# A change to a kernel

A Trainium2 kernel in raw Bass. Each change is traced through the code before it is run; then its result is given, and at the end why.

## The inputs

From the reference program:

~~~python
D_MODEL = 1024
BATCH = 1
SEQ = 128
DEPTH = 2
DEC_BATCH = 1
DEC_SEQ = 1024
PAST_LEN = 128
GRID_W = 64
N_MIXERS = 2
EXPAND = 2
D_INNER = EXPAND * D_MODEL
N_HEADS = 8
HEAD_DIM = D_INNER // (2 * N_HEADS)
V_DIM = 2 * HEAD_DIM
AXIS_DIM = HEAD_DIM // 2
ROPE_BASE = 10000.0
N_FOURIER_GROUPS = 8
FOURIER_GROUP_DIM = D_INNER // N_FOURIER_GROUPS
N_FOURIER_LAYERS = (DEPTH + 1) // 2
N_ATTN_LAYERS = DEPTH // 2
Q_BLOCK = 128
EPS = 1e-6
LAMBDA_STD = 0.1
kernel_name = 'hybrid_fnet_diffattn_dit_step'
_drawn_inputs = setup_inputs
def setup_inputs(seed: int = 0) -> dict:
    key = jax.random.key(seed)
    ks = jax.random.split(key, 19)
    nrm = jax.random.normal
    f32 = jnp.float32
    return {
        'x_prompt': nrm(ks[0], (BATCH, SEQ, D_MODEL), f32),
        'x_sample': nrm(ks[1], (DEC_BATCH, DEC_SEQ, D_MODEL), f32),
        'cache_k': nrm(ks[2], (DEC_BATCH, N_ATTN_LAYERS, PAST_LEN, N_HEADS, 2 * HEAD_DIM), f32),
        'cache_v': nrm(ks[3], (DEC_BATCH, N_ATTN_LAYERS, PAST_LEN, N_HEADS, V_DIM), f32),
        'c': nrm(ks[4], (DEC_BATCH, D_MODEL), f32),
        'c_ctx': nrm(ks[5], (D_MODEL,), f32),
        'norm_g': 1.0 + 0.01 * nrm(ks[6], (DEPTH, D_MODEL), f32),
        'w_ada': 0.5 * D_MODEL ** -0.5 * nrm(ks[7], (DEPTH, D_MODEL, 3 * D_MODEL), f32),
        'b_ada': 0.01 * nrm(ks[8], (DEPTH, 3 * D_MODEL), f32),
        'w_in_fourier': D_MODEL ** -0.5 * nrm(ks[9], (N_FOURIER_LAYERS, D_MODEL, 2 * D_INNER), f32),
        'w_out_fourier': D_INNER ** -0.5 * nrm(ks[10], (N_FOURIER_LAYERS, D_INNER, D_MODEL), f32),
        'w_in_attn': D_MODEL ** -0.5 * nrm(ks[11], (N_ATTN_LAYERS, D_MODEL, 4 * D_INNER), f32),
        'w_out_attn': D_INNER ** -0.5 * nrm(ks[12], (N_ATTN_LAYERS, D_INNER, D_MODEL), f32),
        'lam_q1': LAMBDA_STD * nrm(ks[13], (N_ATTN_LAYERS, HEAD_DIM), f32),
        'lam_k1': LAMBDA_STD * nrm(ks[14], (N_ATTN_LAYERS, HEAD_DIM), f32),
        'lam_q2': LAMBDA_STD * nrm(ks[15], (N_ATTN_LAYERS, HEAD_DIM), f32),
        'lam_k2': LAMBDA_STD * nrm(ks[16], (N_ATTN_LAYERS, HEAD_DIM), f32),
        'subln_g': 1.0 + 0.01 * nrm(ks[17], (N_ATTN_LAYERS, V_DIM), f32),
        'final_norm_g': 1.0 + 0.01 * nrm(ks[18], (D_MODEL,), f32),
    }
def setup_inputs(seed=0):
    import zlib
    import numpy as np
    out = dict(_drawn_inputs(seed))
    spreads = {}
    factors = {'cache_k': 7.531,
     'cache_v': 6.55,
     'norm_g': 5.907,
     'b_ada': 4.032,
     'lam_q1': 64.0,
     'lam_k1': 64.0,
     'lam_q2': 7.231,
     'lam_k2': 7.907,
     'subln_g': 63.831,
     'final_norm_g': 32.638}
    for name, (base, spread) in spreads.items():
        noise = np.random.default_rng([zlib.crc32(name.encode()), seed]).standard_normal(out[name].shape)
        drawn = base * np.exp(spread * noise) if base else spread * noise
        out[name] = __import__('jax').numpy.asarray(drawn.astype(out[name].dtype))
    for name, factor in factors.items():
        out[name] = (out[name] * factor).astype(out[name].dtype)
    return out
~~~

## The kernel

This version passes the check below. Parts that the changes do not touch are left out, as marked.

~~~python
import math
from contextlib import ExitStack
import numpy as np
import concourse.bass as bass
from concourse import mybir
F32 = mybir.dt.float32
F32R = mybir.dt.float32r
ALU = mybir.AluOpType
ACT = mybir.ActivationFunctionType
AX = mybir.AxisListType
P = 128
D = 1024
DT = D // P
NS = 1024
NP = 128
T = NS + NP
CH = 384
NCH = T // CH
TT = T // P
H = 8
E = 2048
ET = E // P
UC = 256
# ... lines 24 to 26 left out
QUAD = 4 * P
HIGH = 168448
SLOTS = 578
SPEC = 580
# ... lines 31 to 35 left out
BANK = 512
def split3(ap):
    return ap.rearrange("p (a b) -> p a b", a=NCH)
def passes(w_hi, w_lo, x_hi, x_lo):
    return ((w_hi, x_hi), (w_hi, x_lo), (w_lo, x_hi))
class Shared:
    def own(self, semaphore):
        self.semaphores.append(semaphore)
        return semaphore
    def close_stage(self, nc):
        for semaphore in self.semaphores:
            nc.gpsimd.sem_clear(semaphore)
        for semaphore in self.cleared:
            nc.release_semaphore(semaphore)
        self.semaphores, self.cleared = [], self.semaphores
class InverseRms:
    def __init__(self, sh, sem, ps, name, first, stop, sum_bank, banks):
        self.sh, self.ps, self.first, self.stop, self.sum_bank, self.banks = sh, ps, first, stop, sum_bank, banks
        self.summed, self.rooted, self.inverted, self.spread, self.done = (
            sem(f"{name}_rms_{n}") for n in ("summed", "rooted", "inverted", "spread", "done"))
    def factor(self):
        return self.sh.rms[:, self.first:self.stop]
    def sums(self, pe):
        for t in range(self.first, self.stop):
            mm = pe.matmul(self.ps[:, self.sum_bank, t:t + 1], self.sh.ss[:, t * P:(t + 1) * P], self.sh.ones[:, 0:1],
                           start=(t == self.first), stop=True, skip_group_check=True)
        mm.then_inc(self.summed, 1)
    def turns(self, pe):
        pe.wait_ge(self.inverted, 1)
        for t in range(self.first, self.stop):
            bank, at = self.banks[(t - self.first) // NCH], t % NCH
            mm = pe.transpose(self.ps[:, bank, at * P:(at + 1) * P], self.sh.rms[:, t:t + 1].to_broadcast([P, P]), self.sh.ident[:, :])
            if at == NCH - 1:
                mm.then_inc(self.spread, 1)
    def root(self, act):
        act.wait_ge(self.summed, 1)
        act.activation(self.factor(), self.ps[:, self.sum_bank, self.first:self.stop], ACT.Sqrt, bias=self.sh.eps[:, 0:1],
                       scale=1.0 / D).then_inc(self.rooted, 1)
    def copies(self, act):
        for k, bank in enumerate(self.banks):
            c = self.first // NCH + k
            act.wait_ge(self.spread, k + 1)
            act.copy(self.sh.ss[:, c * CH:(c + 1) * CH], self.ps[:, bank, 0:CH]).then_inc(self.done, 1)
    def invert(self, dve):
        dve.wait_ge(self.rooted, 1)
        dve.reciprocal(self.factor(), self.factor()).then_inc(self.inverted, 1)
class HeadTiles:
    def __init__(self, nc, sh, q_d, k_d, past_k, v_d, past_v, g_d, y_d):
        self.q_d, self.k_d, self.past_k, self.g_d, self.y_d = q_d, k_d, past_k, g_d, y_d
        self.v_d, self.past_v = v_d, past_v
        self.q, self.k, at = [], [], sh.base
# ... lines 87 to 98 left out
    def load(self, eng, n, s, half):
        arrived = self.arrived[s][half]
        for part in range(2):
            q, k = self.q[s][part][:, half, :].bitcast(F32), self.k[s][part][:, half, :].bitcast(F32)
            eng.dma_start(q, self.q_d[part][n, half][:, 0:NS]).then_inc(arrived, 16)
            eng.dma_start(k[:, 0:NS], self.k_d[part][n, half][:, 0:NS]).then_inc(arrived, 16)
            eng.dma_start(k[:, NS:KEYS], self.past_k[part][n, half]).then_inc(arrived, 16)
    def load_values(self, eng, n, s):
        for part in range(2):
# ... lines 108 to 110 left out
class ProjectTiles:
    def __init__(self, nc, sh, w_src):
        def tile(name, shape, offset, dt=F32R):
            return nc.alloc_sbuf_tensor_at(f"p1_{name}", shape, dt, offset=sh.base + offset)
        self.w_src = w_src
# ... lines 116 to 119 left out
        at = {(0, 1): (73728, 79872), (0, 0): (86016, 104448), (1, 0): (92160, 110592), (1, 1): (98304, 116736)}
        self.quarter = {key: tuple(tile(f"h{key[0]}{key[1]}_{part}", [P, DT // 2, CH], offset)
                                   for part, offset in zip(("hi", "lo"), offsets)) for key, offsets in at.items()}
        self.w_raw = tile("w_raw", [P, 2, DT * UC], 122880, F32)
        self.w = [[tile(f"w{s}_{part}", [P, DT, UC], offset + 8192 * k) for k, part in enumerate(("hi", "lo"))]
                  for s, offset in enumerate((139264, 49152))]
# ... lines 126 to 129 left out
        self.w_hi_done, self.w_lo_done = (nc.alloc_semaphore(f"p1_{n}") for n in ("w_hi_done", "w_lo_done"))
# ... lines 131 to 138 left out
    def load_x(self, eng, x_src, c):
        tok = slice(c * CH, (c + 1) * CH)
        into = self.x_late[:, :, :] if c == NCH - 1 else self.x[:, :, tok]
        eng.dma_start(into, x_src.rearrange("d p t -> p d t")[:, :, tok]).then_inc(self.x_in[c], 16)
    def load_w(self, eng, n):
        eng.dma_start(self.w_raw[:, n % 2, :], self.w_src[n]).then_inc(self.raw_in[n % 2], 16)
    def raw(self, n):
        return self.w_raw[:, n % 2, :].rearrange("p (d c) -> p d c", c=UC)
    def split_hi(self, act, n, b, s=0, rows=slice(0, DT)):
        cols = slice(b * P, (b + 1) * P)
        act.wait_ge(self.raw_in[n % 2], 16 * (n // 2) + 16)
        act.copy(self.w[s][0][:, rows, cols], self.raw(n)[:, rows, cols]).then_inc(self.w_hi_done, 1)
    def split_lo(self, dve, n, b, count, s=0, rows=slice(0, DT)):
        cols = slice(b * P, (b + 1) * P)
        dve.wait_ge(self.w_hi_done, count)
        dve.tensor_tensor(self.w[s][1][:, rows, cols], self.raw(n)[:, rows, cols],
                          self.w[s][0][:, rows, cols].bitcast(F32), ALU.subtract).then_inc(self.w_lo_done, 1)
class OutTiles:
# ... lines 157 to 165 stand in the diff
        early = tile("x_early", [P, 6, CH], 194560)
        late = tile("x_late", [P, 2, CH], 186368)
        self.x = [early[:, d, :] for d in range(6)] + [late[:, d, :] for d in range(2)]
        self.sq = tile("sq", [P, CH], 203776)
# ... lines 170 to 201 stand in the diff
        act.wait_ge(self.w_in[e], 16)
        for ds in self.AHEAD_D:
            act.copy(self.w[:, ds, 0, e, :], self.raw(e, ds)).then_inc(self.ahead_hi, 1)
    def ahead_w_lo(self, dve, e):
        for k, ds in enumerate(self.AHEAD_D):
            dve.wait_ge(self.ahead_hi, 2 * e + k + 1)
            dve.tensor_tensor(self.w[:, ds, 1, e, :], self.raw(e, ds), self.w[:, ds, 0, e, :].bitcast(F32),
# ... lines 209 to 227 stand in the diff
        self.ps = ps
        self.x = nc.alloc_sbuf_tensor_at("f_x", [P, DT, XW], F32, offset=sh.base + 152384)
        self.w_raw = nc.alloc_sbuf_tensor_at("f_w_raw", [P, 3, 2, QUAD], F32, offset=sh.base + 36992)
        early = lambda name, width, offset, dt: nc.alloc_sbuf_tensor_at(f"f_early_{name}", [P, 2, width], dt, offset=sh.base + offset)
# ... lines 232 to 234 left out
        self.stored = [nc.alloc_semaphore(f"p0_stored{s}") for s in range(2)]
        self.raw_in = [nc.alloc_semaphore(f"f_raw_in{s}") for s in range(3)]
# ... lines 237 to 239 left out
    def load_w(self, eng, w_u, j, q, d):
        eng.dma_start(self.w_raw[:, j % 3].rearrange("p a b -> p (a b)"), w_u[q, d]).then_inc(self.raw_in[j % 3], 16)
def modulated_gate(nc, sh, fold, x_in, cond, w_ada, b_ada, norm_g, lam_in, subln, final_g, ident, w_src, g_d, w_u):
    with ExitStack() as ctx:
        def at(name, shape, offset, dt=F32):
            return nc.alloc_sbuf_tensor_at(f"g_{name}", shape, dt, offset=sh.base + offset)
        def sem(name):
            return sh.own(nc.alloc_semaphore(f"g_{name}"))
        wada0 = at("wada0", [P, DT, 2 * D], 0)
        sq = at("sq", [P, 2, T], 189376)
# ... lines 250 to 256 left out
        w_raw = at("w_raw", [P, 2, DT * UC], 90336)
        w_hi = at("w_hi", [P, 2, DT, UC], 106720, F32R)
        w_lo = at("w_lo", [P, 2, DT, UC], 123104, F32R)
        stage = at("stage", [P, 2, T], 139488)
# ... lines 261 to 269 left out
        ps = fold.ps
# ... lines 271 to 302 left out
        stored = fold.stored
# ... lines 304 to 724 left out
def project(nc, sh, tiles, x_src, x_stored, rope, out, kept_d, past, ahead, heads):
# ... lines 726 to 744 left out
    with ExitStack() as ctx:
        def at(name, shape, offset, dt=F32):
            return nc.alloc_sbuf_tensor_at(f"p1_{name}", shape, dt, offset=sh.base + offset)
        def sem(name):
            return sh.own(nc.alloc_semaphore(f"p1_{name}"))
# ... lines 750 to 775 left out
        ps = ctx.enter_context(nc.psum_tensor("p1_ps", [P, 8, BANK], F32))
# ... lines 777 to 787 left out
        for semaphore in x_stored:
            sh.own(semaphore)
        raw_in = [sh.own(semaphore) for semaphore in tiles.raw_in]
        w_hi_done, w_lo_done = sh.own(tiles.w_hi_done), sh.own(tiles.w_lo_done)
# ... lines 792 to 812 left out
            sem(f"own_{n}") for n in ("hi", "lo", "multiplied", "squared", "logged", "rooted", "factor", "scaled",
                                      "back", "gated"))
# ... lines 815 to 1198 left out
        def _(dve):
# ... lines 1200 to 1363 left out
            for j in range(H):
                p = j % 2
                def next_lo():
                    n = UNITS + j + 1
                    dve.wait_ge(w_hi_done, v_ready(j + 1))
                    dve.tensor_tensor(tiles.w[1 - p][1][:].rearrange("p d c -> p (d c)"), tiles.w_raw[:, n % 2, :],
                                      tiles.w[1 - p][0][:].rearrange("p d c -> p (d c)").bitcast(F32), ALU.subtract).then_inc(w_lo_done, 1)
                for at, t in enumerate(ORDER):
                    if at == 4 and j + 1 < H:
                        next_lo()
                    dve.wait_ge(v_hi_done, j * TT + at + 1)
# ... lines 1375 to 1381 stand in the diff
            return nc.alloc_sbuf_tensor_at(f"f_{name}", shape, dt, offset=offset)
        def size(shape):
            return 4 * math.prod(shape[1:])
        def own(name, shape, dt=F32):
            offset = (free[0] + 31) // 32 * 32
            free[0] = offset + size(shape)
            return at(name, shape, dt, offset), offset
        def sem(name):
            return sh.own(nc.alloc_semaphore(f"f_{name}"))
# ... lines 1391 to 1393 left out
        hp_lo, _ = own("hp_lo", [P, DT, SLOTS], F32R)
        free[0] += size([P, 3, 2, QUAD])
        w_raw = fold.w_raw
        w_sum, _ = own("w_sum", [P, 2, QUAD])
        w_hi, _ = own("w_hi", [P, 3, QUAD], F32R)
        w_lo, _ = own("w_lo", [P, 3, QUAD], F32R)
        free[0] += 8768
        hm_hi, hm_at = own("hm_hi", [P, DT, SLOTS], F32R)
        hm_lo, _ = own("hm_lo", [P, DT, SLOTS], F32R)
        u_hi, u_lo, u_at = [], [], []
        for q in range(2):
            for name, into in (("u_hi", u_hi), ("u_lo", u_lo)):
                tile, offset = own(f"{name}{q}", [P, 2, TILE5, QUAD], F32R)
                into.append(tile)
                u_at.append(offset)
        ny_raw, _ = own("ny_raw", [P, DT * H])
        ny_hi, _ = own("ny_hi", [P, DT, H], F32R)
        ny_lo, _ = own("ny_lo", [P, DT, H], F32R)
        un_hi, _ = own("un_hi", [P, TILE5, P], F32R)
        un_lo, _ = own("un_lo", [P, TILE5, P], F32R)
        ny_rows, _ = own("ny_rows", [H, SLOTS])
        late = [hm_at]
        def aliased(name, shape, dt=F32):
            offset = (late[0] + 31) // 32 * 32
            late[0] = offset + size(shape)
            return at(name, shape, dt, offset)
        tok_raw = aliased("tok_raw", [P, TOKC])
        chan_raw = aliased("chan_raw", [P, CHANC])
        tok_hi = aliased("tok_hi", [P, TOKC], F32R)
        tok_lo = aliased("tok_lo", [P, TOKC], F32R)
        chan_hi = aliased("chan_hi", [P, 4, P], F32R)
# ... lines 1425 to 1431 stand in the diff
        y = aliased("y", [P, 2, 2, T])
        g = aliased("g", [P, 3, 2, T])
        ps = fold.ps
        raw_in = [sh.own(semaphore) for semaphore in fold.raw_in]
# ... lines 1436 to 1442 left out
        w_hi_done = sem("w_hi_done")
        w_lo_done = sem("w_lo_done")
# ... lines 1445 to 1453 left out
        const_lo = sem("const_lo")
        tok_done = sem("tok_done")
# ... lines 1456 to 1461 stand in the diff
        g_in = [sem(f"g_in{s}") for s in range(3)]
        y_out = [nc.alloc_semaphore(f"f_y_out{s}") for s in range(2)]
        sh.heads_stored = [(semaphore, 16 * H // 2) for semaphore in y_out]
        for semaphore in fold.stored:
            sh.own(semaphore)
        BLOCKS = [(0, 0), (0, 1), (1, 1), (1, 0)]
        CHUNKS = len(BLOCKS) * DT
        BANKS = len(BLOCKS) * TILE5
# ... lines 1470 to 1492 left out
        first_piece = {}
        count = 0
# ... lines 1495 to 1504 left out
        def _(sp):
            def load_w(j):
                q = BLOCKS[j // DT][0]
                sp.wait_ge(w_summed, j - 4)
                fold.load_w(sp, w_u, j, q, j % DT)
# ... lines 1510 to 1523 left out
            for s in range(2):
                sp.dma_start(g[:, s], g_d[s]).then_inc(g_in[s], 16)
            sp.wait_ge(spec_lo, first_piece[H] + 2)
            for n in range(2):
                load_row(n)
            sp.dma_start(g[:, 2], g_d[2]).then_inc(g_in[2], 16)
            for n in range(H):
                s = n % 2
                if n + 2 < H:
                    sp.wait_ge(chan_done, n + 1)
# ... lines 1534 to 1542 stand in the diff
        def _(pe):
            for j in range(1, CHUNKS):
# ... lines 1545 to 1550 left out
                else:
                    pe.wait_ge(w_lo_done, j - 1)
# ... lines 1553 to 1555 left out
                for t in range(TILE5):
                    bank = TILE5 * b + t
# ... lines 1558 to 1581 left out
            def tokens(n):
                q, at_col = n // 4, (n % 4) * P
                for k, (what, part) in enumerate(pieces(n)):
# ... lines 1585 to 1588 left out
                    order = [f"{kind}0", f"{kind}1", f"{kind}4"] if part == 0 else [f"{kind}2", f"{kind}3"]
                    for m, name in enumerate(order):
                        t = int(name[1])
                        if n == H:
                            hi, lo = (x[0:rows(t), t, :] for x in (un_hi, un_lo))
                        else:
                            hi, lo = (x[q][0:rows(t), what == "B", t, at_col:at_col + P] for x in (u_hi, u_lo))
# ... lines 1596 to 1601 left out
            def spectra(n):
                s = n % 2
                pe.wait_ge(spec_lo, first_piece[n] + 4)
                pe.wait_ge(row_in[s], 32 * (n // 2) + 32)
                if n >= 2:
                    pe.wait_ge(gated, n - 1)
# ... lines 1608 to 1612 left out
                for near in range(2):
                    bank = 3 + 2 * s + near
# ... lines 1615 to 1623 stand in the diff
                    for m in range(2):
                        for p, (a, tile) in enumerate(passes(chan_hi[:, near + 2 * m, :], chan_lo[:, near + 2 * m, :], ab_hi, ab_lo)):
                            mm = pe.matmul(ps[:, 7, 68 * near:68 * near + 68], a, tile[:, s, m, 256:324],
                                           start=(m == 0 and p == 0), stop=(m == 1 and p == 2), skip_group_check=True)
                mm.then_inc(chan_done, 1)
            tokens(0)
            turn_ny()
            pe.wait_ge(bank_lo, BANKS + 1)
            tokens(H)
            tokens(1)
            for n in range(H):
# ... lines 1635 to 1640 stand in the diff
            pool.memset(un_lo[:].bitcast(F32), 0.0).then_inc(zeroed, 1)
        @block.scalar
        def _(act):
            def weights_hi(j):
# ... lines 1645 to 1647 left out
                act.copy(w_hi[:, j % 3, :], w_sum[:, j % 2, :]).then_inc(w_hi_done, 1)
            def rows_hi(k):
                h_hi = (hp_hi, hm_hi)[k // DT]
                act.copy(h_hi[:, k % DT, :], fold.rows(k)).then_inc(fold_hi, 1)
# ... lines 1652 to 1693 left out
            def spectrum_hi(n):
                for k, (what, part) in enumerate(pieces(n)):
                    piece = first_piece[n] + k
                    act.wait_ge(tok_done, piece + 1)
# ... lines 1698 to 1703 left out
                    act.copy(into, ps[0:held, piece % 3, 0:wide]).then_inc(spec_hi, 1)
            for n in UNITS:
# ... lines 1706 to 1711 stand in the diff
            def step(op):
                done[0] += 1
                op.then_inc(gate_step, 1)
            def settle():
                dve.wait_ge(gate_step, done[0])
            def weights_sum(j):
                dve.wait_ge(raw_in[j % 3], 16 * (j // 3) + 16)
                if j >= 4:
                    dve.wait_ge(w_lo_done, j - 3)
# ... lines 1721 to 1775 left out
            def spectrum_lo(n, k):
                what, part = pieces(n)[k]
                piece = first_piece[n] + k
                dve.wait_ge(spec_hi, piece + 1)
                span, wide = spectrum_at(part), width(what, part)
                if n == H:
                    into, hi, held = an_lo[0:H, span], an_hi[0:H, span], H
                else:
                    held = P - (what == "B")
                    into, hi = (x[0:held, n % 2, int(what == "B"), span] for x in (ab_lo, ab_hi))
                dve.tensor_tensor(into, ps[0:held, piece % 3, 0:wide], hi.bitcast(F32), ALU.subtract).then_inc(spec_lo, 1)
            def gate(n):
                s = n % 2
                f, fc = ps[:, 3 + 2 * s:5 + 2 * s, :].rearrange("p a b -> p (a b)"), ps[:, 7, :]
                ya, yb, ga, gb = y[:, s, 0, :], y[:, s, 1, :], g[:, n % 3, 0, :], g[:, n % 3, 1, :]
                def pair(x, begin, step, take):
# ... lines 1792 to 1805 stand in the diff
                step(dve.tensor_tensor(yb[:, NS:T:127], fc[:, 2:135:132], gb[:, NS:T:127], ALU.mult))
                settle()
                dve.tensor_tensor(ya[0:1, NS + 64:T], fc[0:1, 3:67], ga[0:1, NS + 64:T], ALU.mult)
                dve.tensor_tensor(yb[0:1, NS + 64:T], fc[0:1, 71:135], gb[0:1, NS + 64:T], ALU.mult)
                dve.tensor_tensor(yb[0:1, NS:NS + 1], fc[0:1, 70:71], gb[0:1, NS:NS + 1], ALU.mult)
# ... lines 1811 to 1819 stand in the diff
                    spectrum_lo(n + 2, 2)
                settle()
                dve.tensor_tensor(ya[0:1, 512:767], f[0:1, 1:256], ga[0:1, 512:767], ALU.mult)
                dve.tensor_tensor(ya[0:1, 768:NS], f[0:1, 256:512], ga[0:1, 768:NS], ALU.mult)
                dve.tensor_tensor(yb[0:1, 512:NS], f[0:1, 512:NS], gb[0:1, 512:NS], ALU.mult).then_inc(gated, 1)
                if n + 2 < H:
                    spectrum_lo(n + 2, 3)
            for n in UNITS[:3]:
                for k in range(len(pieces(n))):
# ... lines 1829 to 1854 stand in the diff
        x_out = tiles.x_out
        if y_out is not None:
            for semaphore in x_out:
                sh.own(semaphore)
        w_hi_done, w_lo_done, y_hi_done, y_lo_done = (
            sh.own(semaphore) for semaphore in (tiles.w_hi_done, tiles.w_lo_done, tiles.y_hi_done, tiles.y_lo_done))
        e_done = sem("e_done")
        tile_done = sem("tile_done")
        x_in = [sem(f"x_in{d}") for d in range(DT)]
# ... lines 1864 to 1881 stand in the diff
        @block.sync
# ... lines 1883 to 1889 stand in the diff
                    sp.wait_ge(semaphore, count)
                sp.wait_ge(y_lo_done, k - NR + 1)
                tiles.load_y(sp, y_src, k, c, e)
# ... lines 1893 to 1909 stand in the diff
                for d in range(DT):
                    sp.wait_ge(x_done, DT * c + d + 1)
                    sp.dma_start(x_dst[d][:, chunk(c)], x[d]).then_inc(x_out[d], 16)
# ... lines 1913 to 1930 left out
            else:
                for d in range(DT):
# ... lines 1933 to 1936 left out
                    if d == 6:
                        sp.wait_ge(tile_done, DT * LAST + 6)
                        for n in range(2):
                            following.load_w(sp, n)
                    sp.wait_ge(x_done, DT * LAST + d + 1)
                    sp.dma_start(x_dst[d][:, chunk(LAST)], x[d]).then_inc(x_out[d], 16)
        @block.tensor
# ... lines 1944 to 1957 stand in the diff
                        if e == 0 and c > 0:
                            pe.wait_ge(x_done, DT * (c - 1) + d + 1)
                        mm = products(d, e)
                        if e == ET - 1:
                            mm.then_inc(tile_done, 1)
                    if e < ET - 1:
                        mm.then_inc(e_done, 1)
# ... lines 1965 to 1983 left out
        def freed(eng, c, e):
            if e == ET - 1:
                eng.wait_ge(tile_done, DT * (c + 1))
            else:
                eng.wait_ge(e_done, (ET - 1) * c + e + 1)
        @block.scalar
        def _(act):
            def y_hi_half(c, e):
                k = place[c, e]
# ... lines 1993 to 2004 stand in the diff
                    y_hi_half(0, e)
                if e >= LAG:
                    y_hi_half(1, e - LAG)
            for e in range(ET - LAG, ET - 1):
# ... lines 2009 to 2038 left out
        def _(dve):
# ... lines 2040 to 2053 stand in the diff
                dve.wait_ge(sq_done, DT * c + d + 1)
                if d == 0:
                    dve.tensor_copy(sh.ss[:, chunk(c)], sq[:, :]).then_inc(ss_done, 1)
                else:
                    dve.wait_ge(ss_done, DT * c + d)
# ... lines 2059 to 2064 stand in the diff
                if e == 4:
                    for semaphore, count in stored:
                        dve.wait_ge(semaphore, count)
# ... lines 2068 to 2139 left out
        def sem(name):
            return sh.own(nc.alloc_semaphore(f"a_{name}"))
        q, k, v = keys_in.q, keys_in.k, keys_in.v
        def at(name, shape, offset, dt=F32):
            return nc.alloc_sbuf_tensor_at(f"a_{name}", shape, dt, offset=sh.base + offset)
        e = at("e", [P, 2, 2, KEYS], 69632)
        at_hi, at_lo = (at(n, [P, TT, P], 144384 + 4608 * k, F32R) for k, n in enumerate(("at_hi", "at_lo")))
        on = at("on", [P, 2, UC], 153600)
# ... lines 2148 to 2157 left out
        y_out = [nc.alloc_semaphore(f"a_y_out{s}") for s in range(2)]
        for semaphore, count in sh.values_stored:
# ... lines 2160 to 2176 left out
        gated = sem("gated")
# ... lines 2178 to 2494 left out
def build(nc, a):
    with ExitStack() as ctx:
        sh = Shared()
        sh.semaphores, sh.cleared = [], []
        def sb(name, shape):
            return ctx.enter_context(nc.sbuf_tensor(name, shape, F32))
        sh.ones = sb("ones", [P, P])
        sh.cond = sb("cond_silu", [P, DT, 2])
        sh.bias = sb("ada_bias", [P, 2, 3 * DT, 2])
        sh.norm_g = sb("norm_g_cols", [P, 2, DT, 2])
        sh.ident = sb("ident", [P, P])
        sh.rms = sb("rms", [P, TT])
        sh.eps = sb("eps", [P, 1])
        sh.mod = sb("mod", [P, 2, 3 * DT, 2])
        sh.ss = sb("ss", [P, T])
        sh.neg_lam = sb("neg_lam", [P, 1])
        sh.subln = sb("subln_col", [P, 2])
        sh.final_g = sb("final_g_col", [P, DT])
        sh.base = (nc.sbuf_base + 31) // 32 * 32
# ... lines 2514 to 2529 stand in the diff
        keys_in = HeadTiles(nc, sh, by_part("q", halves), by_part("k", halves),
                            by_part("k_past", "p (n c t) -> n c p t", n=H, c=2), by_part("v", "n p t v -> n p t v"),
                            by_part("v_past", "p (n v) -> n p v", n=H), tiles(a["g1"]), tiles(a["y1"]))
# ... lines 2533 to 2541 left out
        sh.close_stage(nc)
        first_y = OutTiles(nc, sh, 1)
        with nc.psum_tensor("a_ps", [P, 8, BANK], F32) as attention_ps:
# ... lines 2545 to 2551 stand in the diff
    sample = np.concatenate([2 * half, 2 * half + 1, -2 * (half + 1), -(2 * half + 1)]) % NS
# ... lines 2553 to 2561 left out
def tables():
    grid_w, axis = 64, 64
    inv = np.float32(10000.0) ** (-np.arange(0, axis, 2, dtype=np.float32) / np.float32(axis))
    tok = frequencies()[0]
# ... lines 2566 to 2600 left out
    half, axis, f = np.meshgrid(np.arange(2), np.arange(2), np.arange(32), indexing="ij")
# ... lines 2602 to 2609 left out
    def units(w, order=None):
# ... lines 2611 to 2658 left out
    order = stored_tokens()
# ... lines 2660 to 2667 left out
~~~

## The check

Each version is built for the chip and then run in the instruction-level simulator with its race detector on. The run must end, and the outputs must be finite and agree with the reference within bounds. A version can fail by a data race, a semaphore race, a deadlock, NaN or inf, wrong values, a read of memory that it has not written, or a refusal by the build. The simulator fills memory that was never written with NaN and refuses most reads of bytes that still belong to an earlier tile.

## Change 1, to the kernel above

~~~diff
--- before.py
+++ after.py
@@ -157,9 +157,15 @@
     NR, NW = 4, 4
     AHEAD_D, LATE_D = (slice(0, 5), slice(7, 8)), slice(5, 7)
     HELD, AFTER = range(0, 5), (7, 5, 6)
+    STAGED = (4, 0)
+    BANKS = ((5, 6, 7, 4, 0, 1, 2, 3), range(DT))
+    STAGED_D, WAITING_D, LATER_D = (4, 5, 6, 7), 3, (0, 1, 2)
     def __init__(self, nc, sh, layer):
         def tile(name, shape, offset):
             return nc.alloc_sbuf_tensor_at(f"o{layer}_{name}", shape, F32, offset=sh.base + offset)
+        self.staged, self.banks = self.STAGED[layer], self.BANKS[layer]
+        if self.staged:
+            self.stage = tile("stage", [P, self.staged, 4 * BANK], 114688)
         self.y_raw = tile("y_raw", [P, self.NR, CH], 180224)
         self.w_raw = tile("w_raw", [P, 2, D], 186368)
         self.w_more = tile("w_more", [P, 2, D], 194560)
@@ -170,32 +176,59 @@
         self.y_in = [nc.alloc_semaphore(f"o{layer}_y_in{s}") for s in range(self.NR)]
         self.w_in = [nc.alloc_semaphore(f"o{layer}_w_in{s}") for s in range(self.NW)]
         self.x_out = [nc.alloc_semaphore(f"o{layer}_x_out{d}") for d in range(DT)]
+    LAG = 4
+    order = []
+    for e in range(ET):
+        order += [(0, e)] + ([(1, e - LAG)] if e >= LAG else [])
+    for e in range(ET - LAG, ET):
+        order += [(1, e)]
+    for e in range(ET):
+        order += [(2, e)]
     def begin(self, nc, sh, layer):
-        w_at, y_at = ((49152, 0), (0, 131072))[layer]
+        w_at = (49152, 0)[layer]
         def at(name, shape, offset):
             return nc.alloc_sbuf_tensor_at(f"o{layer}_{name}", shape, F32R, offset=sh.base + offset)
         self.w = at("w", [P, DT, 2, ET, P], w_at)
-        self.y_hi, self.y_lo = at("y_hi", [P, ET, CH], y_at), at("y_lo", [P, ET, CH], y_at + 24576)
+        if layer == 0:
+            y = at("y", [P, ET, 2, CH], 0)
+            self.y = [[y[:, (e + 6) % ET, part, :] for e in range(ET)] for part in range(2)]
+        else:
+            y = [at(f"y_{part}", [P, ET, CH], offset) for part, offset in (("hi", 131072), ("lo", 155648))]
+            self.y = [[y[part][:, e, :] for e in range(ET)] for part in range(2)]
         self.w_hi_done, self.w_lo_done, self.y_hi_done, self.y_lo_done = (
             nc.alloc_semaphore(f"o{layer}_{n}") for n in ("w_hi_done", "w_lo_done", "y_hi_done", "y_lo_done"))
-        if layer == 1:
-            self.ahead_hi, self.ahead_lo = (nc.alloc_semaphore(f"o{layer}_{n}") for n in ("ahead_hi", "ahead_lo"))
+        if layer == 0:
+            self.later_hi, self.later_lo = (nc.alloc_semaphore(f"o{layer}_{n}") for n in ("later_hi", "later_lo"))
+        self.ahead_hi, self.ahead_lo = (nc.alloc_semaphore(f"o{layer}_{n}") for n in ("ahead_hi", "ahead_lo"))
     def raw_row(self, e):
-        return (self.w_more if e in (2, 3) else self.w_raw)[:, e % 2, :]
+        if e < self.staged:
+            return self.stage[:, e, BANK:BANK + D]
+        return (self.w_more if e - self.staged in (2, 3) else self.w_raw)[:, e % 2, :]
+    def raw_y(self, k):
+        return self.stage[:, k, BANK + D:BANK + D + CH] if k < self.staged else self.y_raw[:, k % self.NR, :]
+    def row_in(self, e):
+        p = e - self.staged
+        if p < self.NW:
+            return self.w_in[p % self.NW], 16 if p < 0 or self.staged == 0 else 32
+        return self.w_in[p % 2], 16 * (p // 2) + 16 * (self.staged > 0)
+    def staged_raw(self, d):
+        return self.stage[:, :, BANK + d * P:BANK + (d + 1) * P]
+    def staged_hi(self, act, d, done):
+        act.copy(self.w[:, d, 0, 0:self.staged, :], self.staged_raw(d)).then_inc(done, 1)
+    def staged_lo(self, dve, d, done):
+        dve.tensor_tensor(self.w[:, d, 1, 0:self.staged, :], self.staged_raw(d), self.w[:, d, 0, 0:self.staged, :].bitcast(F32),
+                          ALU.subtract).then_inc(done, 1)
     def raw(self, e, ds):
         return self.raw_row(e).rearrange("p (d c) -> p d c", c=P)[:, ds, :]
     def products(self, pe, ps, d, e):
-        for j, (a, m) in enumerate(passes(self.w[:, d, 0, e, :], self.w[:, d, 1, e, :], self.y_hi[:, e, :], self.y_lo[:, e, :])):
-            mm = pe.matmul(ps[:, d, 0:CH], a, m, start=(e == 0 and j == 0), stop=(e == ET - 1 and j == 2))
+        for j, (a, m) in enumerate(passes(self.w[:, d, 0, e, :], self.w[:, d, 1, e, :], self.y[0][e], self.y[1][e])):
+            mm = pe.matmul(ps[:, self.banks[d], 0:CH], a, m, start=(e == 0 and j == 0), stop=(e == ET - 1 and j == 2))
         return mm
     def w_hi(self, act, e, ds=slice(0, DT)):
-        if e < self.NW:
-            act.wait_ge(self.w_in[e], 16)
-        else:
-            act.wait_ge(self.w_in[e % 2], 16 * (e // 2))
+        act.wait_ge(*self.row_in(e))
         act.copy(self.w[:, ds, 0, e, :], self.raw(e, ds)).then_inc(self.w_hi_done, 1)
     def w_lo(self, dve, e, ds=slice(0, DT)):
-        dve.wait_ge(self.w_hi_done, e + 1)
+        dve.wait_ge(self.w_hi_done, e - self.staged + 1)
         dve.tensor_tensor(self.w[:, ds, 1, e, :], self.raw(e, ds), self.w[:, ds, 0, e, :].bitcast(F32),
                           ALU.subtract).then_inc(self.w_lo_done, 1)
     def ahead_w_hi(self, act, e):
@@ -209,19 +242,23 @@
                               ALU.subtract).then_inc(self.ahead_lo, 1)
     def first_y_hi(self, act, e):
         act.wait_ge(self.y_in[e % self.NR], 16)
-        act.copy(self.y_hi[:, e, :], self.y_raw[:, e % self.NR, :]).then_inc(self.y_hi_done, 1)
+        act.copy(self.y[0][e], self.raw_y(e)).then_inc(self.y_hi_done, 1)
     def first_y_lo(self, dve, e):
         dve.wait_ge(self.y_hi_done, e + 1)
-        dve.tensor_tensor(self.y_lo[:, e, :], self.y_raw[:, e % self.NR, :], self.y_hi[:, e, :].bitcast(F32),
+        dve.tensor_tensor(self.y[1][e], self.raw_y(e), self.y[0][e].bitcast(F32),
                           ALU.subtract).then_inc(self.y_lo_done, 1)
     def load_y(self, eng, y_src, k, c, e):
-        eng.dma_start(self.y_raw[:, k % self.NR, :], y_src[e][:, c * CH:(c + 1) * CH]).then_inc(self.y_in[k % self.NR], 16)
+        eng.dma_start(self.raw_y(k), y_src[e][:, c * CH:(c + 1) * CH]).then_inc(self.y_in[k % self.NR], 16)
     def load_w(self, eng, w_src, e):
-        eng.dma_start(self.raw_row(e), w_src[e]).then_inc(self.w_in[e if e < self.NW else e % 2], 16)
+        eng.dma_start(self.raw_row(e), w_src[e]).then_inc(self.row_in(e)[0], 16)
     def load(self, eng, y_src, w_src):
         for e in range(self.NR):
             self.load_y(eng, y_src, e, 0, e)
             self.load_w(eng, w_src, e)
+    def load_next(self, eng, y_src, w_src):
+        for p, (c, e) in enumerate(self.order[self.NR:2 * self.NR]):
+            self.load_y(eng, y_src, self.NR + p, c, e)
+            self.load_w(eng, w_src, self.staged + p)
 XW = 1156
 class FoldTiles:
     def __init__(self, nc, sh, ps):
@@ -1375,7 +1412,7 @@
                     dve.tensor_tensor(v_lo[:, t, :], ps[:, 4 * p + at % 3, 0:UC], v_hi[:, t, :].bitcast(F32),
                                       ALU.subtract).then_inc(drained[p], 1)
                     own_attention(j, at)
-def fourier_mix(nc, sh, fold, w_u, w_ny, g_d, y_d, dft_tok, dft_chan, ahead):
+def fourier_mix(nc, sh, fold, w_u, w_ny, g_d, y_d, dft_tok, dft_chan, following, y_rows, w_out):
     with ExitStack() as ctx:
         free = [nc.sbuf_base]
         def at(name, shape, dt, offset):
@@ -1425,7 +1462,7 @@
         chan_lo = aliased("chan_lo", [P, 4, P], F32R)
         late[0] = hp_at
         ab_hi = aliased("ab_hi", [P, 2, 2, SPEC], F32R)
-        ab_lo = aliased("ab_lo", [P, 2, 2, SPEC], F32R)
+        ab_lo = at("ab_lo", [P, 2, 2, SPEC], F32R, sh.base + 76800)
         an_hi = aliased("an_hi", [P, SPEC], F32R)
         an_lo = aliased("an_lo", [P, SPEC], F32R)
         late[0] = sh.base + 30720
@@ -1456,6 +1493,7 @@
         spec_hi = sem("spec_hi")
         spec_lo = sem("spec_lo")
         row_in = [sem(f"row_in{s}") for s in range(2)]
+        halves_done = sem("halves_done")
         chan_done = sem("chan_done")
         ctx_gated = sem("ctx_gated")
         gated = sem("gated")
@@ -1534,9 +1572,11 @@
                     load_row(n + 2)
                 if n == H - 2:
                     sp.wait_ge(tok_done, first_piece[H - 1] + 4)
-                    ahead(sp)
+                    following.load_next(sp, y_rows, w_out)
                 sp.wait_ge(gated, n + 1)
                 sp.dma_start(y_d[n], y[:, s]).then_inc(y_out[s], 16)
+                if n == 3:
+                    following.load(sp, y_rows, w_out)
                 if n + 3 < H:
                     sp.dma_start(g[:, n % 3], g_d[n + 3]).then_inc(g_in[n % 3], 16)
         @block.tensor
@@ -1615,9 +1655,10 @@
                     for m in range(2):
                         for p, (a, tile) in enumerate(passes(chan_hi[:, near + 2 * m, :], chan_lo[:, near + 2 * m, :], ab_hi, ab_lo)):
                             for half, x in enumerate(moving(tile, m, near)):
-                                pe.matmul(ps[:, bank, 256 * half:256 * half + 256], a, x,
-                                          start=(m == 0 and p == 0 and half == 0), stop=(m == 1 and p == 2),
-                                          skip_group_check=True)
+                                mm = pe.matmul(ps[:, bank, 256 * half:256 * half + 256], a, x,
+                                               start=(m == 0 and p == 0 and half == 0), stop=(m == 1 and p == 2),
+                                               skip_group_check=True)
+                mm.then_inc(halves_done, 1)
                 if n >= 1:
                     pe.wait_ge(ctx_gated, n)
                 for near in range(2):
@@ -1635,6 +1676,17 @@
                 spectra(n)
                 if n + 2 < H:
                     tokens(n + 2)
+            def staged_products(k, es):
+                pe.wait_ge(following.ahead_lo, k + 1)
+                for e in es:
+                    pe.wait_ge(following.y_lo_done, e + 1)
+                    following.products(pe, ps, following.STAGED_D[k], e)
+            for es in (range(0, 2), range(2, 4)):
+                for k in range(2):
+                    staged_products(k, es)
+            staged_products(2, range(4))
+            pe.wait_ge(gated, H - 1)
+            staged_products(3, range(4))
         @block.gpsimd
         def _(pool):
             pool.memset(un_hi[:].bitcast(F32), 0.0).then_inc(zeroed, 1)
@@ -1706,6 +1758,16 @@
                 spectrum_hi(n)
                 if n == 0:
                     ny_hi_half()
+                if n == H - 2:
+                    for e in range(following.staged):
+                        act.wait_ge(following.w_in[e], 16)
+                    for d in following.STAGED_D[0:2]:
+                        following.staged_hi(act, d, following.ahead_hi)
+                    for e in range(following.staged):
+                        following.first_y_hi(act, e)
+            act.wait_ge(tok_done, first_piece[H - 1] + 4)
+            for d in (*following.STAGED_D[2:4], following.WAITING_D):
+                following.staged_hi(act, d, following.ahead_hi)
         @block.vector
         def _(dve):
             done = [0]
@@ -1792,14 +1854,13 @@
                     return x[:, begin:begin + 2 * step].rearrange("p (a b) -> p a b", b=step)[:, :, take]
                 def turned(x, begin, step, take):
                     return x[:, begin:begin + 2 * step].rearrange("p (a b) -> p a b", b=step)[:, ::-1, take]
-                dve.wait_ge(chan_done, n + 1)
+                dve.wait_ge(halves_done, n + 1)
                 dve.wait_ge(g_in[n % 3], 16 * (n // 3) + 16)
                 if n >= 2:
                     dve.wait_ge(y_out[s], 16 * (n // 2))
                 step(dve.tensor_tensor(ya[:, 0:NS], f, ga[:, 0:NS], ALU.mult))
                 step(dve.tensor_tensor(yb[:, 0:768:767], f[:, 0:768:767], gb[:, 0:768:767], ALU.mult))
-                if n + 2 < H:
-                    spectrum_lo(n + 2, 0)
+                dve.wait_ge(chan_done, n + 1)
                 step(dve.tensor_tensor(pair(ya, NS, 64, slice(0, 64)), pair(fc, 2, 69, slice(0, 64)), pair(ga, NS, 64, slice(0, 64)), ALU.mult))
                 step(dve.tensor_tensor(pair(yb, NS + 1, 63, slice(0, 63)), turned(fc, 3, 68, slice(0, 63)),
                                   pair(gb, NS + 1, 63, slice(0, 63)), ALU.mult))
@@ -1811,9 +1872,11 @@
                 dve.tensor_tensor(ya[0:1, 767:768], fc[0:1, 0:1], ga[0:1, 767:768], ALU.mult)
                 dve.tensor_tensor(yb[0:1, 0:1], fc[0:1, 69:70], gb[0:1, 0:1], ALU.mult).then_inc(ctx_gated, 1)
                 if n + 2 < H:
-                    spectrum_lo(n + 2, 1)
+                    spectrum_lo(n + 2, 0)
                 step(dve.tensor_tensor(pair(yb, 1, 511, slice(0, 255)), turned(f, 1, 511, slice(0, 255)),
                                   pair(gb, 1, 511, slice(0, 255)), ALU.mult))
+                if n + 2 < H:
+                    spectrum_lo(n + 2, 1)
                 step(dve.tensor_tensor(pair(yb, 0, 512, slice(256, 512)), turned(f, 0, 512, slice(256, 512)),
                                   pair(gb, 0, 512, slice(256, 512)), ALU.mult))
                 if n + 2 < H:
@@ -1829,26 +1892,40 @@
                     spectrum_lo(n, k)
                 if n == 0:
                     ny_lo_half()
+            def staged_lo(k):
+                dve.wait_ge(following.ahead_hi, k + 1)
+                following.staged_lo(dve, (*following.STAGED_D, following.WAITING_D)[k], following.ahead_lo)
             for n in range(H):
+                if n == H - 3:
+                    for k in range(2):
+                        staged_lo(k)
+                if n == H - 2:
+                    for e in range(2):
+                        following.first_y_lo(dve, e)
+                if n == H - 1:
+                    for e in range(2, 4):
+                        following.first_y_lo(dve, e)
+                    dve.wait_ge(chan_done, H)
+                    for k in range(2, 5):
+                        staged_lo(k)
                 gate(n)
-def out_project(nc, sh, layer, y_src, w_src, x_src, x_dst, tiles, stored, y_out=None, following=None, ps=None):
+def out_project(nc, sh, layer, y_src, w_src, x_src, x_dst, tiles, stored, ps, y_out=None, following=None):
     with ExitStack() as ctx:
         def at(name, shape, offset, dt=F32):
             return nc.alloc_sbuf_tensor_at(f"o{layer}_{name}", shape, dt, offset=sh.base + offset)
         def sem(name):
             return sh.own(nc.alloc_semaphore(f"o{layer}_{name}"))
         LAST = NCH - 1
-        if layer == 0:
-            tiles.begin(nc, sh, layer)
-        AHEAD = (0, 2)[layer]
-        if AHEAD > 0:
-            for semaphore in (tiles.ahead_hi, tiles.ahead_lo):
+        staged = tiles.staged
+        AHEAD = staged or 2
+        for semaphore in (tiles.ahead_hi, tiles.ahead_lo):
+            sh.own(semaphore)
+        if staged:
+            for semaphore in (tiles.later_hi, tiles.later_lo):
                 sh.own(semaphore)
-        w, y_hi, y_lo = tiles.w, tiles.y_hi, tiles.y_lo
         done_x = at("done_x", [P, LAST, DT, CH], 0)
-        w_raw, y_raw, x, sq, NR = tiles.w_raw, tiles.y_raw, tiles.x, tiles.sq, tiles.NR
-        if ps is None:
-            ps = ctx.enter_context(nc.psum_tensor(f"o{layer}_ps", [P, 8, BANK], F32))
+        x, sq, NR, banks = tiles.x, tiles.sq, tiles.NR, tiles.banks
+        LOADED = 2 * NR if staged else NR
         for semaphore, count in stored:
             sh.own(semaphore)
         y_in, w_in = ([sh.own(semaphore) for semaphore in kept] for kept in (tiles.y_in, tiles.w_in))
@@ -1864,18 +1941,14 @@
         x_done = sem("x_done")
         sq_done = sem("sq_done")
         ss_done = sem("ss_done")
-        early_rms = InverseRms(sh, sem, ps, "early", 0, 2 * NCH, 6, (5, 7))
+        early_rms = InverseRms(sh, sem, ps, "early", 0, 2 * NCH, banks[6], (banks[5], banks[7]))
         if y_out is not None:
             last_rms = InverseRms(sh, sem, ps, "last", 2 * NCH, TT, 0, (1,))
             again_in = [sem(f"again_in{c}") for c in range(LAST)]
             normed = sem("normed")
             y_stored = sem("y_stored")
-        LAG = 4
-        order = []
-        for e in range(ET):
-            order += [(0, e)] + ([(1, e - LAG)] if e >= LAG else [])
-        order += [(1, e) for e in range(ET - LAG, ET)] + [(2, e) for e in range(ET)]
-        place = {step: k for k, step in enumerate(order)}
+        LAG = tiles.LAG
+        place = {step: k for k, step in enumerate(tiles.order)}
         def chunk(c):
             return slice(c * CH, (c + 1) * CH)
         block = ctx.enter_context(nc.Block())
@@ -1883,7 +1956,7 @@
         def _(sp):
             def load_y(c, e):
                 k = place[c, e]
-                if k < NR:
+                if k < LOADED:
                     return
                 if c == 0 and e in (ET - 4, ET - 2):
                     semaphore, count = stored[(e - ET + 4) // 2]
@@ -1893,17 +1966,18 @@
             def load_x(c, d):
                 sp.dma_start(x[d], x_src[d][:, chunk(c)]).then_inc(x_in[d], 16)
             for e in range(ET):
-                if e >= tiles.NW:
-                    sp.wait_ge(w_lo_done, e - 3 if e < tiles.NW + 2 else e - 1)
+                p = e - staged
+                if p >= tiles.NW:
+                    sp.wait_ge(w_lo_done, p - 3 if p < tiles.NW + 2 else p - 1)
                     tiles.load_w(sp, w_src, e)
                 load_y(0, e)
                 if e >= LAG:
                     load_y(1, e - LAG)
-                if 6 <= e < 12:
-                    load_x(0, e - 6)
+                if 6 <= p < 12:
+                    load_x(0, p - 6)
             for e in range(ET - LAG, ET):
                 load_y(1, e)
-            sp.wait_ge(w_lo_done, ET)
+            sp.wait_ge(w_lo_done, ET - staged)
             for d in (6, 7):
                 load_x(0, d)
             for c in range(LAST):
@@ -1944,14 +2018,24 @@
         def _(pe):
             def products(d, e):
                 return tiles.products(pe, ps, d, e)
+            if staged:
+                for k, d in enumerate((tiles.WAITING_D, *tiles.LATER_D)):
+                    if k == 0:
+                        pe.wait_ge(tiles.ahead_lo, len(tiles.STAGED_D) + 1)
+                    else:
+                        pe.wait_ge(tiles.later_lo, k)
+                    for e in range(staged):
+                        mm = products(d, e)
+                        if k == len(tiles.LATER_D):
+                            mm.then_inc(e_done, 1)
             for c in range(LAST):
-                for e in range(ET):
+                for e in range(staged if c == 0 else 0, ET):
                     pe.wait_ge(y_lo_done, place[c, e] + 1)
                     early = c == 0 and e < AHEAD
                     if early:
                         pe.wait_ge(tiles.ahead_lo, 2 * e + 2)
                     elif c == 0:
-                        pe.wait_ge(w_lo_done, e + 1)
+                        pe.wait_ge(w_lo_done, e - staged + 1)
                     for d in tiles.AFTER if early else range(DT):
                         if early and d == 5:
                             pe.wait_ge(w_lo_done, e + 1)
@@ -1993,12 +2077,16 @@
                 act.wait_ge(y_in[k % NR], 16 * (k // NR + 1))
                 if c > 0:
                     freed(act, c - 1, e)
-                act.copy(y_hi[:, e, :], y_raw[:, k % NR, :]).then_inc(y_hi_done, 1)
+                act.copy(tiles.y[0][e], tiles.raw_y(k)).then_inc(y_hi_done, 1)
             def square(c, d):
                 act.wait_ge(x_done, DT * c + d + 1)
                 if c + d > 0:
                     act.wait_ge(ss_done, DT * c + d)
                 act.activation(sq[:, :], x[d], ACT.Square).then_inc(sq_done, 1)
+            if staged:
+                for d in tiles.LATER_D:
+                    tiles.staged_hi(act, d, tiles.later_hi)
+                act.wait_ge(tiles.later_lo, len(tiles.LATER_D))
             for e in range(ET):
                 if e >= AHEAD:
                     tiles.w_hi(act, e)
@@ -2040,14 +2128,14 @@
             def y_lo_half(c, e):
                 k = place[c, e]
                 dve.wait_ge(y_hi_done, k + 1)
-                dve.tensor_tensor(y_lo[:, e, :], y_raw[:, k % NR, :], y_hi[:, e, :].bitcast(F32), ALU.subtract).then_inc(y_lo_done, 1)
+                dve.tensor_tensor(tiles.y[1][e], tiles.raw_y(k), tiles.y[0][e].bitcast(F32), ALU.subtract).then_inc(y_lo_done, 1)
             def evict(c, d):
                 dve.wait_ge(tile_done, DT * c + d + 1)
                 dve.wait_ge(x_in[d], 16 * (c + 1))
                 cut = NS - c * CH
                 for m, tok in enumerate((slice(0, min(CH, cut)), slice(min(CH, cut), CH))):
                     if tok.stop > tok.start:
-                        op = dve.scalar_tensor_tensor(x[d][:, tok], ps[:, d, tok], sh.mod[:, layer, 2 * DT + d, m:m + 1], x[d][:, tok],
+                        op = dve.scalar_tensor_tensor(x[d][:, tok], ps[:, banks[d], tok], sh.mod[:, layer, 2 * DT + d, m:m + 1], x[d][:, tok],
                                                       ALU.mult, ALU.add)
                 op.then_inc(x_done, 1)
             def add(c, d):
@@ -2059,6 +2147,10 @@
                     dve.tensor_tensor(sh.ss[:, chunk(c)], sh.ss[:, chunk(c)], sq[:, :], ALU.add).then_inc(ss_done, 1)
             def normalise(tile, d, factor):
                 dve.scalar_tensor_tensor(tile, tile, sh.final_g[:, d:d + 1], factor, ALU.mult, ALU.mult).then_inc(normed, 1)
+            if staged:
+                for k, d in enumerate(tiles.LATER_D):
+                    dve.wait_ge(tiles.later_hi, k + 1)
+                    tiles.staged_lo(dve, d, tiles.later_lo)
             for e in range(ET):
                 if e >= AHEAD:
                     tiles.w_lo(dve, e)
@@ -2514,16 +2606,18 @@
         def tiles(x):
             return x.rearrange("(n b) p t -> n p b t", b=2)
         mixed_y = OutTiles(nc, sh, 0)
+        mixed_y.begin(nc, sh, 0)
         with nc.psum_tensor("gf_ps", [P, 8, BANK], F32) as gate_fourier_ps:
             fold = FoldTiles(nc, sh, gate_fourier_ps)
             modulated_gate(nc, sh, fold, a["xT"], a["cond"], a["w_ada"], a["b_ada"], a["norm_g"], a["lam"], a["subln"], a["final_g"],
                            a["ident"], a["w_in0"], a["g0"], a["w_u"])
             sh.close_stage(nc)
             fourier_mix(nc, sh, fold, a["w_u"], a["w_ny"], tiles(a["g0"]), tiles(a["y0"]), a["dft_tok"], a["dft_chan"],
-                        lambda eng: mixed_y.load(eng, a["y0"], a["w_out0"]))
-        sh.close_stage(nc)
-        projected = ProjectTiles(nc, sh, a["w_in1"])
-        out_project(nc, sh, 0, a["y0"], a["w_out0"], a["xT"], a["x1"], mixed_y, sh.heads_stored, following=projected)
+                        mixed_y, a["y0"], a["w_out0"])
+            sh.close_stage(nc)
+            projected = ProjectTiles(nc, sh, a["w_in1"])
+            out_project(nc, sh, 0, a["y0"], a["w_out0"], a["xT"], a["x1"], mixed_y, sh.heads_stored, gate_fourier_ps,
+                        following=projected)
         sh.close_stage(nc)
         halves = "n c b r t -> n c (b r) t"
         by_part = lambda what, view, **sizes: [a[f"{what}_{part}"].rearrange(view, **sizes) for part in ("hi", "lo")]
@@ -2545,7 +2639,7 @@
             attention(nc, sh, keys_in, tiles(a["g1"]), tiles(a["y1"]), lambda eng: first_y.load(eng, a["y1"], a["w_out1"]), first_y,
                       attention_ps)
             sh.close_stage(nc)
-            out_project(nc, sh, 1, a["y1"], a["w_out1"], a["x1"], a["x2"], first_y, sh.heads_stored, y_out=a["yT"], ps=attention_ps)
+            out_project(nc, sh, 1, a["y1"], a["w_out1"], a["x1"], a["x2"], first_y, sh.heads_stored, attention_ps, y_out=a["yT"])
         sh.close_stage(nc)
 def frequencies():
     half = np.arange(NS // 4)
~~~

### Trace

1. The hunks, in order.
- OutTiles constants and `stage`: [P,4,2048] F32 at base+114688 for layer 0, bank maps.
- `order`, `begin`: layer 0 puts `y` at base+0 as [P,16,2,384], rotated by 6; later/ahead semaphores.
- `raw_row`, `raw_y`, `row_in`, `staged_*`, `load_next`: raw sources and counts.
- `fourier_mix`: `ab_lo` moves to base+76800; `halves_done` is added; loads at n==3 and n==6; PE, ACT and DVE do staged work; the `spectrum_lo` calls shift.
- `out_project`: PSUM handed over, `LOADED`=8, row counts shifted by 4, later splits, `tiles.y`.
- `build`: `begin` runs early and `gf_ps` spans three stages.

2. Does `stage` fit inside live data? `w` is at 49152; d steps 16384 bytes, part 8192, e 512. So d=4 starts at 114688 and `stage[k]` covers w[4,0], w[4,1], w[5,0], w[5,1]. Raw weights use bytes 2048..6143 of each 8192 (e=4..11) and raw y uses 6144..7679 (e=12..14). Split results for e=0..3 use bytes 0..2047. No overlap.

3. Who held those bytes? The Fourier layout sums to hm_hi 74432, hm_lo 92928, u_hi0 111424, u_lo0 131904, u_hi1 152384 (equal to `f_x`), u_lo1 172864, end 193344. Stage 114688..147455 lies in the q=0 tiles, read by `tokens(0..3)`. SP loads after `gated`>=4, and gate(3) follows those matmuls. Ordered.

4. Are DRAM rows 0..3 stored at that load? gate(2) waits `y_out[0]`>=16 and gate(3) waits `y_out[1]`>=16, so heads 0 and 1 have landed. `load_next` takes order[4:8] = (0,4),(1,0),(0,5),(1,1); it needs heads 0 and 2. SP has passed `gated`>=6, and gate(4) waited `y_out[0]`>=32. Ordered.

5. Counts. Rows 0..3 bring `w_in` to 16, rows 4..7 to 32. Row 8 has p=4: 16*2+16=48, correct. Row 10: 64, correct. Layer 1 keeps 16*(p//2). For y, k=4 waits 16*(1+1)=32, correct. SP reloads `w_raw` for p=4 at `w_lo_done`>=1 and for p=6 at >=5, each being the slot's last reader.

6. Staged splits. d=4,5 write into free q=0 bytes. d=6,7 reach the q=1 tiles; ACT first waits `tok_done` for head 7's last piece, and DVE follows `ahead_hi`. d=3 hi is 98304..100351 and lo 106496..108543, in the token and channel constants. DVE waits `chan_done`>=H before the lo; ACT's hi relies on those bytes being token constants. TOKC is left out, so this stays unsettled.

7. `ab_lo` at 76800..86079: g is 49152..76799, so it starts exactly after. It lies over the raw constants; their split and TOKC are left out, so its upper edge cannot be checked.

8. PSUM. d=4,5,6 use banks 0,1,2, last used by the pieces of `tokens(7)`; `spectra(7)` waits for all four `spec_lo` counts. d=7 uses bank 3, released by `gated`>=H-1; d=3 uses bank 4, likewise free. gate(7) reads 5, 6 and 7 only. Each bank's e=0 matmul has start, and the banks differ, so interleaving the groups clears no other group's bits, as the Trainium skill's PSUM page describes the zero region.

9. Deadlock? Before gate(5) DVE needs `ahead_hi` 1 and 2. ACT gives them after `spectrum_hi(6)`, whose pieces need spec_lo of head 6, done in gate(4). Before gate(7) DVE needs `chan_done` 8; `spectra(7)` needs `gated`>=6 and `ctx_gated`>=7, both given by gate(6). It moves on. In gate(n), `halves_done` covers banks 3..6 and `chan_done` still precedes each `fc` read and each `ab_lo` rewrite.

10. In `out_project`, could `w_hi` for e=4 overwrite stage data still unread? ACT waits `later_lo`>=3, the last stage reader. The line `act.wait_ge(tiles.later_lo, len(tiles.LATER_D))` closes it.

11. Now the new y layout against Fourier's outgoing `y`. That tile is [P,2,2,1152] F32 at base+30720: half 0 is 30720..39935, half 1 is 39936..49151. The new `self.y` slot is (e+6)%16, 3072 bytes each: e=0..3 take 18432..30719, below `y` and above `an_lo` (which ends at 13920). e=4 takes 30720..33791, with its hi part at 30720..32255; e=5 takes 33792..36863.

12. Before the change `y_hi` was 0..24575, clear of Fourier's `y`, and `y_lo` for e=4 began at 24576+6144=30720. The DVE guard at `if e == 4: for semaphore, count in stored: dve.wait_ge(...)` sits at exactly that trip. Now ACT writes the hi half there too. Does ACT wait for the store?

13. ACT's path to y_hi_half(0,4): three `staged_hi`, `later_lo`>=3, `w_hi(act,4)` waiting `w_in[0]`>=32, then `act.wait_ge(y_in[k % NR], 16 * (k // NR + 1))` with k=4, then the copy. c=0, so `freed` is skipped. `w_in[0]` and `y_in[0]` come from `load_next`, issued at n==6 before `sp.wait_ge(gated, n + 1)` and the store `sp.dma_start(y_d[6], y[:, 0])`. DVE's `later_lo` comes before its stored wait. gate(7) waits `y_out[1]`>=48, not `y_out[0]`>=64.

14. Does the stage boundary order it? Fourier's SP code ends without waiting on `y_out`; those semaphores are carried over as `heads_stored` for later waits. An engine barrier shows the store was issued, not that it finished: the Trainium skill's DMA page gives the completion semaphore as the ordering a kernel author has. Whether the Block's end also drains DMAs is not printed, but the passing code carries these semaphores across it.

15. Which trips are exposed? e=4 and e=5 (k=4 and 6), preloaded, so no SP wait stands between; both hit half 0, the source of the head 6 store. For e=6 (k=8) SP loads only after `y_lo_done`>=5, which lies behind DVE's stored wait. In the old code ACT touched none of these bytes.

16. Layer 1 keeps its addresses, identity banks and NR loads; nothing new there.

17. Weighing: waits, counts, banks and staged aliases close, apart from the constants' unseen size. The open place is ACT's copy into `tiles.y[0][4]` at base+30720 while the store of `y[:, 0]` for head 6 may still read it, with no wait between. gate(7) makes real overlap unlikely, yet no semaphore orders the two. The forecast is a data race in SBUF; a pass would need the stage end to order the DMA.

Verdict before the run: it fails with a data race (chance of passing: 27 in 100).

### Result

The version failed with a data race.

~~~text
RaceCondition: Single-core race (core 0)
WRITE(o0_y_57) without proper synchronization with prior op READ(f_y_2533) that updates f_y_out0 to 64, but this WRITE only waited on f_y_out0 >= 48. The prior op is SDMA packets on HWDGE queue of SP (qSPDynamicHW) engines 0,1,2,3,4,5,6,7,8,9,10,11,12,13,14,15 (#160 on engine 0).
Prior Instruction I-2660 :  SP DMACopy wait:S[f_gated]>=7 out=[dt.float32@y0_dram_set+1769472:[[1152, 128], [147456, 2], [1, 1152]]] in=[dt.float32@f_y_2533_set:[[4608, 128], [1152, 2], [1, 1152]]] queue=qSPDynamicHW mode=Copy oob_is_err=True cce_op=AluOpType.bypass single_packet=False ant_dge_precooked=True  update:S[f_y_out0]+=16
Current Instruction I-6145 : ACT TensorCopy wait:S[o0_y_in0]>=32 out=[dt.float32r@o0_y_57_set+7680:[[12288, 128], [1, 384]]] in=[dt.float32@o0_y_raw_50_set:[[1536, 128], [1, 384]]]  update:S[o0_y_hi_done]++1
~~~

## Trying a fix

Steps 11 to 15 found this fault. The message's write `o0_y_57` at element 7680 is byte 30720, slot 10 for e=4. I-2660, head 6's store, raises `f_y_out0` to 64, while ACT's I-6145 is ordered only behind 48. ACT needs the `stored` waits that DVE makes at e=4.

~~~diff
--- before.py
+++ after.py
@@ -2088,4 +2088,6 @@
                     tiles.staged_hi(act, d, tiles.later_hi)
                 act.wait_ge(tiles.later_lo, len(tiles.LATER_D))
+                for semaphore, count in stored:
+                    act.wait_ge(semaphore, count)
             for e in range(ET):
                 if e >= AHEAD:
~~~

ACT now waits for 64 on both `f_y_out` semaphores before its first copy into `tiles.y[0]`, which covers e=4 to 6 over half 0 and e=7 to 9 over half 1. Both stores were issued in the earlier stage and wait for nothing here, so no cycle arises, and 64 is each semaphore's final count. The remaining risk is a fault hidden in the left-out lines, such as loads for the next stage over the rotated y slots. Chance of passing: 85 in 100.

The patched version passed the check.

The pass bears out that the added waits give ACT the missing order; the version was not run on a chip. The wait on `f_y_out0` supplies it: e=4 and e=5 lie over half 0, and from e=6 on the loads follow DVE's `stored` waits through `y_lo_done`, as step 15 says. The wait on `f_y_out1` is more than this fault needs. It cures the fault and keeps the layout and preloads. It gives up overlap between the stores and ACT's `w_hi` for e=4, which stands behind the waits too.

The forecast's "before its first copy into `tiles.y[0]`" is false: `first_y_hi` copies e=0..3 earlier, into slots below the old `y`.

## Why change 1 failed

The deciding rule comes from the message and the Trainium skill's DMA page: of the values of a DMA's own semaphore, only the full completion count shows that it has finished. Before the change `y_hi` ended at byte 24575, so the `stored` wait on DVE at `if e == 4:` was enough while only `y_lo` reached those bytes. A chip could store overwritten bytes of head 6; how likely the overlap is was not measured.

The trace in hindsight. The forecast was right. Steps 11 to 15 decided it. The result settles step 14's doubt: the stage end did not order the store.

Step 9 is false once and loose once. "both given by gate(6)": `gated` reaches 6 in gate(5), and only `ctx_gated` 7 comes from gate(6). "whose pieces need spec_lo of head 6" is loose: `spectrum_hi` is printed waiting for `tok_done`, and `spectrum_lo` for `spec_hi`. Only the fourth piece can need a `spec_lo` of its own head, since four pieces share three banks (`piece % 3`); the wait in `tokens` is left out. The no-deadlock conclusion stands.

Step 11 has a small slip, if `hp_at` is base: `aliased` rounds the start of `an_lo` up from 11600 to 11616, so it ends at 13936, not 13920. That is still below 18432.

Steps 6 and 7 rested on left-out sizes (TOKC). The patched version keeps those addresses, so the simulator found no fault there. Step 17's "unlikely" was a guess about timing.

To carry over. When a buffer is moved over bytes that an earlier stage's outgoing DMA still reads, check each engine that now writes them for its own path to that DMA's full completion count; a wait on another engine covers only what depends on it.
